# A change to a kernel

A Trainium2 kernel in Tile. Each change is traced through the code before it is run; then its result is given, and at the end why.

## The inputs

From the reference program:

~~~python
D_MODEL = 1024
BATCH = 1
SEQ = 1024
DEPTH = 1
HEAD_DIM = 64
D_MIX = 2 * D_MODEL
A_HEADS = D_MIX // 4 // HEAD_DIM
A_WIDTH = A_HEADS * HEAD_DIM
A_PATTERNS = ((128, 1), (512, 4), (2048, 16))
B_WIDTH = D_MIX // 2
B_HEADS = B_WIDTH // HEAD_DIM
B_GROUPS = 2
B_STATE = 128
B_CONV = 4
B_CHUNK = 128
C_HEADS = D_MIX // 4 // HEAD_DIM
C_KV_HEADS = 2
C_REP = C_HEADS // C_KV_HEADS
C_WIDTH = C_HEADS * HEAD_DIM
C_KV_WIDTH = C_KV_HEADS * HEAD_DIM
C_WINDOW = 128
BAND_BLOCK = 128
NORM_EPS = 1e-6
A_COLS = 4 * A_WIDTH
B_CONV_CH = B_WIDTH + 2 * B_GROUPS * B_STATE
B_COLS = B_WIDTH + B_CONV_CH + B_HEADS
C_COLS = 2 * C_WIDTH + 2 * C_KV_WIDTH
IN_COLS = A_COLS + B_COLS + C_COLS
kernel_name = "hymba_dilated_ssd_sinkswa_trunk"
_drawn_inputs = setup_inputs
def setup_inputs(seed: int = 0) -> dict:
    key = jax.random.key(seed)
    ks = jax.random.split(key, 16)
    f32 = jnp.float32
    x = jax.random.normal(ks[0], (BATCH, SEQ, D_MODEL), f32)
    c = jax.random.normal(ks[1], (BATCH, D_MODEL), f32)
    ada_w = jax.random.normal(ks[2], (DEPTH, D_MODEL, 3 * D_MODEL), f32) * (0.5 * D_MODEL ** -0.5)
    ada_b = jax.random.normal(ks[3], (DEPTH, 3 * D_MODEL), f32) * 0.02
    pre_norm_w = 1.0 + 0.02 * jax.random.normal(ks[4], (DEPTH, D_MODEL), f32)
    post_norm_w = 1.0 + 0.02 * jax.random.normal(ks[5], (DEPTH, D_MODEL), f32)
    w_in = jax.random.normal(ks[6], (DEPTH, D_MODEL, IN_COLS), f32) * D_MODEL ** -0.5
    conv_w = jax.random.normal(ks[7], (DEPTH, B_CONV, B_CONV_CH), f32) * B_CONV ** -0.5
    conv_b = 0.02 * jax.random.normal(ks[8], (DEPTH, B_CONV_CH), f32)
    dt0 = jnp.exp(jax.random.uniform(ks[9], (DEPTH, B_HEADS), f32,
                                     math.log(1e-3), math.log(1e-1)))
    dt_bias = dt0 + jnp.log(-jnp.expm1(-dt0))
    a_log = jnp.log(jax.random.uniform(ks[10], (DEPTH, B_HEADS), f32, 1.0, 16.0))
    d_skip = 1.0 + 0.02 * jax.random.normal(ks[11], (DEPTH, B_HEADS), f32)
    ssm_norm_w = 1.0 + 0.02 * jax.random.normal(ks[12], (DEPTH, B_WIDTH), f32)
    sinks = 0.5 * jax.random.normal(ks[13], (DEPTH, C_HEADS), f32)
    w_out = jax.random.normal(ks[14], (DEPTH, D_MIX, D_MODEL), f32) * D_MIX ** -0.5
    return {"x": x, "c": c, "ada_w": ada_w, "ada_b": ada_b, "pre_norm_w": pre_norm_w,
            "post_norm_w": post_norm_w, "w_in": w_in, "conv_w": conv_w, "conv_b": conv_b,
            "dt_bias": dt_bias, "a_log": a_log, "d_skip": d_skip, "ssm_norm_w": ssm_norm_w,
            "sinks": sinks, "w_out": w_out}
def setup_inputs(seed=0):
    import zlib
    import numpy as np
    out = dict(_drawn_inputs(seed))
    spreads = {}
    factors = {'pre_norm_w': 6.903,
     'post_norm_w': 22.452,
     'conv_b': 64.0,
     'd_skip': 200.0,
     'ssm_norm_w': 200.0,
     'sinks': 200.0}
    for name, (base, spread) in spreads.items():
        noise = np.random.default_rng([zlib.crc32(name.encode()), seed]).standard_normal(out[name].shape)
        drawn = base * np.exp(spread * noise) if base else spread * noise
        out[name] = __import__('jax').numpy.asarray(drawn.astype(out[name].dtype))
    for name, factor in factors.items():
        out[name] = (out[name] * factor).astype(out[name].dtype)
    return out
~~~

## The kernel

This version passes the check below.

~~~python
import math
from contextlib import ExitStack
import numpy as np
import concourse.bass as bass
import concourse.tile as tile
from concourse import bacc, bass_isa, mybir
from concourse.bass_utils import run_bass_kernel_spmd
from concourse.masks import make_identity
from concourse._compat import with_exitstack
F32 = mybir.dt.float32
F32R = mybir.dt.float32r
AF = mybir.ActivationFunctionType
ALU = mybir.AluOpType
PSUM = bass.MemoryType.PSUM
DRAM = bass.MemoryType.DRAM
P = 128
SEQ = 1024
DM = 1024
NT = SEQ // P
KT = DM // P
IN_COLS = 5904
QA, KA, VA, ZA = 0, 512, 1024, 1536
ZB, XS, BB, CB, DT = 2048, 3072, 4096, 4352, 4608
QC, ZC, KC, VC = 4624, 5136, 5648, 5776
NEG = -1.0e30
EPS = 1e-6
BLK = 192
NEAR_W, CLS_W = 256, 384
def shape_constants():
    p = np.arange(P)[:, None]
    d = np.arange(NEAR_W)[None, :] - p
    near = np.where((d >= 0) & (d <= 128), 0.0, NEG)
    mult = ((d >= 0) & (d <= 128)).astype(np.int64) + ((d >= 0) & (d <= 512) & (d % 4 == 0))
    cls = np.where(mult > 0, 8.0 * np.log(np.maximum(mult, 1)), NEG)
    tri = np.where(d[:, :P] >= 0, 1.0, 0.0)
    return np.concatenate([near, cls[:, :P], cls, tri], axis=1).astype(np.float32)
def fap(ap, off, dims):
    return bass.AP(tensor=ap.tensor, offset=ap.offset + off, ap=[list(ap.ap[0])] + [list(d) for d in dims])
def f32(ap):
    return ap.bitcast(F32)
@with_exitstack
def trunk_kernel(ctx: ExitStack, tc, x, c, ada_w, ada_b, pre_w, post_w, w_in, conv_w, conv_b,
                 dt_bias, a_log, d_skip, ssm_w, sinks, w_out, consts, out):
    nc = tc.nc
    pe, act, dve, pool = nc.tensor, nc.scalar, nc.vector, nc.gpsimd
    const = ctx.enter_context(tc.tile_pool(name="const", bufs=1))
    dram = ctx.enter_context(tc.tile_pool(name="dram", bufs=1, space=DRAM))
    pp = ctx.enter_context(tc.tile_pool(name="pp", bufs=4, space=PSUM))
    pa = ctx.enter_context(tc.tile_pool(name="pa", bufs=2, space=PSUM))
    def bank(tag="s"):
        if tag == "pp":
            t = pp.tile([P, 512], F32, tag="pp", name="pp")
        else:
            t = pa.tile([P, 512], F32, tag=tag, name="pa_" + tag)
        return t
    ident = const.tile([P, P], F32, name="ident")
    make_identity(nc, ident)
    ones = const.tile([P, P], F32, name="ones")
    dve.memset(ones, 1.0)
    zeros = const.tile([P, P], F32, name="zeros")
    dve.memset(zeros, 0.0)
    mhalf = const.tile([P, 1], F32, name="mhalf")
    dve.memset(mhalf, -0.5)
    tri = const.tile([P, P], F32, name="tri")
    y_dram = [dram.tile([P, SEQ], F32, name=f"y_dram{i}") for i in range(16)]
    z_dram = [dram.tile([P, SEQ], F32, name=f"z_dram{i}") for i in range(8)]
    v_dram = dram.tile([SEQ, 6 * BLK], F32, name="v_dram")
    l_dram = [dram.tile([2, SEQ], F32, name=f"l_dram{i}") for i in range(8)]
    m_dram = [dram.tile([2, SEQ], F32, name=f"m_dram{i}") for i in range(4)]
    r_dram = [dram.tile([2, SEQ], F32, name=f"r_dram{i}") for i in range(8)]
    ss_dram = [dram.tile([1, SEQ], F32, name=f"ss_dram{i}") for i in range(2)]
    rs_dram = [dram.tile([1, SEQ], F32, name=f"rs_dram{i}") for i in range(2)]
    at_dram = dram.tile([P, P], F32, name="at_dram")
    hpool_cm = tc.tile_pool(name="hpool", bufs=1)
    hpool = hpool_cm.__enter__()
    h_hi = [hpool.tile([P, SEQ], F32R, name=f"h_hi{i}") for i in range(KT)]
    h_lo = [hpool.tile([P, SEQ], F32R, name=f"h_lo{i}") for i in range(KT)]
    wpool_cm = tc.tile_pool(name="wpool", bufs=2)
    wpool = wpool_cm.__enter__()
    w_in_v = w_in[0].rearrange("(kt p) n -> p kt n", p=P)
    def load_w(col0, n):
        raw = wpool.tile([P, KT, P], F32, tag="w_raw", name="w_raw")
        hi = wpool.tile([P, KT, P], F32R, tag="w_hi", name="w_hi", bufs=3)
        lo = wpool.tile([P, KT, P], F32R, tag="w_lo", name="w_lo", bufs=3)
        nc.sync.dma_start(raw[:, :, :n], w_in_v[:, :, col0:col0 + n])
        act.copy(hi[:, :, :n], raw[:, :, :n])
        dve.tensor_tensor(lo[:, :, :n], raw[:, :, :n], f32(hi[:, :, :n]), op=ALU.subtract)
        return hi, lo
    def proj_step(ps, hi, lo, kt, halves=(0, 1)):
        for i, (w, h) in enumerate(((hi, h_hi), (hi, h_lo), (lo, h_hi))):
            for b in halves:
                pe.matmul(ps[b], w[:, kt, :], h[kt][:, b * 512:(b + 1) * 512],
                          start=(kt == 0 and i == 0), stop=(kt == KT - 1 and i == 2))
    def proj_t(col0):
        hi, lo = load_w(col0, P)
        ps = [bank("pp"), bank("pp")]
        for kt in range(KT):
            proj_step(ps, hi, lo, kt)
        return ps
    def proj_n(pieces, n, evac):
        tiles = []
        for k0 in range(0, KT, 3):
            nk = min(3, KT - k0)
            raw = wpool.tile([P, 3, 328], F32, tag="w_raw", name="wn_raw")
            o = 0
            for c0, m in pieces:
                nc.sync.dma_start(raw[:, :nk, o:o + m], w_in_v[:, k0:k0 + nk, c0:c0 + m])
                o += m
            hi = wpool.tile([P, 3, 328], F32R, tag="w_hi", name="wn_hi", bufs=3)
            act.copy(hi[:, :nk], raw[:, :nk])
            lo = wpool.tile([P, 3, 328], F32R, tag="w_lo", name="wn_lo", bufs=3)
            dve.tensor_tensor(lo[:, :nk], raw[:, :nk], f32(hi[:, :nk]), op=ALU.subtract)
            tiles.append((hi, lo))
        for tt in range(NT):
            ps = bank("pp")
            ts_ = slice(tt * P, (tt + 1) * P)
            for kt in range(KT):
                hi, lo = tiles[kt // 3]
                for i, (h, w) in enumerate(((h_hi, hi), (h_hi, lo), (h_lo, hi))):
                    pe.matmul(ps[:, :n], h[kt][:, ts_], w[:, kt % 3, :n],
                              start=(kt == 0 and i == 0), stop=(kt == KT - 1 and i == 2))
            evac(tt, ps)
            yield
    def row_bcast(ap, n):
        return bass.AP(tensor=ap.tensor, offset=ap.offset, ap=[[0, P], [1, n]])
    rows1 = const.tile([40, P], F32, name="rows1")
    nc.sync.dma_start(rows1[0:8, :], c.rearrange("o (t p) -> (o t) p", p=P))
    nc.gpsimd.dma_start(rows1[8:16, :], pre_w.rearrange("o (t p) -> (o t) p", p=P))
    nc.scalar.dma_start(rows1[16:40, :], ada_b.rearrange("o (t p) -> (o t) p", p=P))
    st_cm = tc.tile_pool(name="startup", bufs=1)
    st = st_cm.__enter__()
    x_v = x[0].rearrange("(tt p) d -> p tt d", p=P)
    x_sb = st.tile([P, NT, DM], F32, name="x_sb")
    ada_v = ada_w[0].rearrange("(kt p) n -> p kt n", p=P)
    def load_ada(j):
        t = st.tile([P, KT, 2, P], F32, tag="ada", name="ada_t", bufs=5)
        for part in range(2):
            nc.sync.dma_start(t[:, :, part, :], ada_v[:, :, part * DM + j * P:part * DM + (j + 1) * P])
        return t
    def load_x(tts):
        for tt in tts:
            nc.sync.dma_start(x_sb[:, tt, :], x_v[:, tt, :])
    first_cols = (BB, CB, XS)
    ada_t = [load_ada(0)]
    load_x(range(4))
    first_w = [load_w(first_cols[0], P)]
    ada_t.append(load_ada(1))
    first_w.append(load_w(first_cols[1], P))
    load_x(range(4, 8))
    for j in range(2, KT):
        ada_t.append(load_ada(j))
        if j == 3:
            first_w.append(load_w(first_cols[2], P))
    nc.sync.dma_start(tri, consts[:, NEAR_W + CLS_W:])
    rows2 = const.tile([68, P], F32, name="rows2")
    nc.sync.dma_start(rows2[0:48, :], conv_w[0].rearrange("k (t p) -> (k t) p", p=P))
    nc.sync.dma_start(rows2[48:60, :], conv_b.rearrange("o (t p) -> (o t) p", p=P))
    nc.sync.dma_start(rows2[60:68, :], ssm_w.rearrange("o (t p) -> (o t) p", p=P))
    dsk = const.tile([8, 2], F32, name="dsk")
    nc.sync.dma_start(dsk, d_skip.rearrange("o (t h) -> (o t) h", h=2))
    dtb = const.tile([P, 16], F32, name="dtb")
    nc.sync.dma_start(dtb, row_bcast(dt_bias, 16))
    aneg = const.tile([P, 16], F32, name="aneg")
    nc.sync.dma_start(aneg, row_bcast(a_log, 16))
    sink_b = const.tile([P, 8], F32, name="sink_b")
    nc.sync.dma_start(sink_b, row_bcast(sinks, 8))
    act.activation(mhalf[:, 0:1], mhalf[:, 0:1], AF.Copy)
    with tc.high_priority():
        ps_c = bank()
        pe.transpose(ps_c[:, :40], rows1, ident[:40, :40])
        cols1 = const.tile([P, 40], F32, name="cols1")
        dve.tensor_copy(cols1, ps_c[:, :40])
        c_th = st.tile([P, 8], F32, name="c_th")
        act.activation(c_th, cols1[:, 0:8], AF.Tanh, scale=0.5)
        dve.tensor_scalar(c_th, c_th, 1.0, 0.5, op0=ALU.add, op1=ALU.mult)
        c_act = const.tile([P, 8], F32, name="c_act")
        dve.tensor_tensor(c_act, c_th, cols1[:, 0:8], op=ALU.mult)
    pre_c = cols1[:, 8:16]
    shift_b = cols1[:, 16:24]
    scale_b1 = const.tile([P, 8], F32, name="scale_b1")
    dve.tensor_scalar(scale_b1, cols1[:, 24:32], 1.0, None, op0=ALU.add)
    ssq = st.tile([P, NT], F32, name="ssq")
    rstd = st.tile([P, NT], F32, name="rstd")
    def normalise(tt):
        sq_junk = st.tile([P, DM], F32, tag="sq_junk", name="sq_junk")
        act.activation(sq_junk, x_sb[:, tt, :], AF.Square, accum_out=ssq[:, tt:tt + 1])
        pool.tensor_scalar(rstd[:, tt:tt + 1], ssq[:, tt:tt + 1], 1.0 / DM, EPS, op0=ALU.mult, op1=ALU.add)
        pool.tensor_tensor(rstd[:, tt:tt + 1], rstd[:, tt:tt + 1], mhalf, op=ALU.pow)
        dve.tensor_scalar(x_sb[:, tt, :], x_sb[:, tt, :], rstd[:, tt:tt + 1], None, op0=ALU.mult)
    def modulation(j, n_pe=0):
        a_t = ada_t[j]
        acc = st.tile([P, 2 * P], F32, tag="ada_acc", name="ada_acc", bufs=2)
        dve.tensor_scalar(acc, a_t[:, 0], c_act[:, 0:1], None, op0=ALU.mult)
        for k in range(1, KT - n_pe):
            dve.scalar_tensor_tensor(acc, a_t[:, k], c_act[:, k:k + 1], acc, op0=ALU.mult, op1=ALU.add)
        ps_m = bank()
        for part in range(2):
            for k in range(KT - n_pe, KT):
                pe.matmul(ps_m[:, part:part + 1], a_t[:, k, part, :], c_act[:, k:k + 1],
                          start=(k == KT - n_pe), stop=False)
            pe.matmul(ps_m[:, part:part + 1], acc[:, part * P:(part + 1) * P], ones[:, 0:1],
                      start=(n_pe == 0), stop=True)
        sc = st.tile([P, 2], F32, tag="sc", name="sc", bufs=3)
        dve.tensor_scalar(sc[:, 0:1], ps_m[:, 0:1], shift_b[:, j:j + 1], None, op0=ALU.add)
        dve.tensor_scalar(sc[:, 1:2], ps_m[:, 1:2], scale_b1[:, j:j + 1], pre_c[:, j:j + 1],
                          op0=ALU.add, op1=ALU.mult)
        return sc
    def channels(j, b, sc):
        ps_t = bank()
        for i in range(4):
            pe.transpose(ps_t[:, i * P:(i + 1) * P], x_sb[:, b * 4 + i, j * P:(j + 1) * P], ident)
        hs = slice(b * 512, (b + 1) * 512)
        h_f = st.tile([P, 512], F32, tag="h_f", name="h_f", bufs=4)
        act.activation(h_hi[j][:, hs], ps_t, AF.Identity, bias=sc[:, 0:1], scale=sc[:, 1:2])
        act.activation(h_f, ps_t, AF.Identity, bias=sc[:, 0:1], scale=sc[:, 1:2])
        dve.tensor_tensor(h_lo[j][:, hs], h_f, f32(h_hi[j][:, hs]), op=ALU.subtract)
    first_ps = [[bank("pp"), bank("pp")], [bank("pp"), bank("pp")], [bank("o"), bank("o")]]
    def first_steps(j, halves, tiles):
        for n in tiles:
            proj_step(first_ps[n], *first_w[n], j, halves)
    scs = [modulation(0, 4)]
    for tt in range(4):
        normalise(tt)
    channels(0, 0, scs[0])
    scs.append(modulation(1, 4))
    first_steps(0, (0,), (0, 1))
    channels(1, 0, scs[1])
    for tt in range(4, 8):
        normalise(tt)
    channels(0, 1, scs[0])
    first_steps(1, (0,), (0, 1))
    channels(1, 1, scs[1])
    first_steps(0, (1,), (0, 1))
    for j in range(2, KT + 1):
        if j < KT:
            scs.append(modulation(j, 3 if j < 3 else 0))
            for b in range(2):
                channels(j, b, scs[j])
        if j == 2:
            first_steps(1, (1,), (0, 1))
        else:
            if j == 4:
                for k in range(3):
                    first_steps(k, (0, 1), (2,))
            first_steps(j - 1, (0, 1), (0, 1) if j < 4 else (0, 1, 2))
    st_cm.__exit__(None, None, None)
    bp_cm = tc.tile_pool(name="bpool", bufs=2)
    bp = bp_cm.__enter__()
    rows3 = bp.tile([8, P], F32, name="rows3", tag="rows3", bufs=1)
    dve.tensor_scalar(rows3.rearrange("t (h p) -> t h p", h=2), fap(dsk, 0, [[1, 2], [0, 64]]), 0.5, None,
                      op0=ALU.mult)
    ps_c = bank()
    pe.transpose(ps_c[:, 0:68], rows2, ident[:68, :68])
    pe.transpose(ps_c[:, 128:136], rows3, ident[:8, :8])
    cols2 = const.tile([P, 68], F32, name="cols2")
    act.copy(cols2, ps_c[:, 0:68])
    d_c = const.tile([P, 8], F32, name="d_c")
    act.copy(d_c, ps_c[:, 128:136])
    ssm_c = const.tile([P, 8], F32, name="ssm_c")
    dve.tensor_scalar(ssm_c, cols2[:, 60:68], 0.5, None, op0=ALU.mult)
    act.activation(aneg, aneg, AF.Exp)
    dve.tensor_scalar(aneg, aneg, -1.0, None, op0=ALU.mult)
    eps_c = const.tile([P, 1], F32, name="eps_c")
    dve.memset(eps_c, EPS)
    def conv_tile(ps, ct, dst):
        raw = bp.tile([P, SEQ + 4], F32, tag="conv_raw", name="conv_raw")
        acc = dst
        pool.memset(raw[:, 0:3], 0.0)
        for b in range(2):
            hs = slice(b * 512, (b + 1) * 512)
            act.copy(raw[:, 3 + b * 512:3 + (b + 1) * 512], ps[b])
            act.activation(acc[:, hs], ps[b], AF.Identity, bias=cols2[:, 48 + ct:49 + ct],
                           scale=cols2[:, 36 + ct:37 + ct])
        for k in (2, 1, 0):
            dve.scalar_tensor_tensor(acc, raw[:, k:k + SEQ], cols2[:, 12 * k + ct:12 * k + ct + 1], acc,
                                     op0=ALU.mult, op1=ALU.add)
        th = raw[:, 3:3 + SEQ]
        act.activation(th, acc, AF.Tanh, scale=0.5)
        dve.scalar_tensor_tensor(dst, th, 1.0, acc, op0=ALU.add, op1=ALU.mult)
    def gate_tile(pool_, tag, bufs, col0):
        ps = proj_t(col0)
        g = pool_.tile([P, SEQ], F32, tag=tag, name=tag, bufs=bufs)
        for b in range(2):
            hs = slice(b * 512, (b + 1) * 512)
            act.activation(g[:, hs], ps[b], AF.Tanh, scale=0.5)
            dve.scalar_tensor_tensor(g[:, hs], g[:, hs], 1.0, ps[b], op0=ALU.add, op1=ALU.mult)
        return g
    def conv_group(g, first=None):
        bt = bp.tile([P, SEQ], F32, tag="bc", name="bt", bufs=3)
        conv_tile(first[0] if first else proj_t(BB + g * P), 8 + g, bt)
        ct = bp.tile([P, SEQ], F32, tag="bc", name="ct", bufs=3)
        conv_tile(first[1] if first else proj_t(CB + g * P), 10 + g, ct)
        xs = []
        for i in range(4):
            xt = bp.tile([P, SEQ], F32, tag="xs", name="xs", bufs=5)
            conv_tile(first[2] if first and i == 0 else proj_t(XS + (4 * g + i) * P), 4 * g + i, xt)
            xs.append(xt)
        return bt, ct, xs
    grp0 = conv_group(0, first_ps)
    dt = const.tile([P, NT, 16], F32, name="dt")
    v_st1 = bp.tile([P, 632], F32, tag="v_st1", name="v_st1", bufs=1)
    pool.memset(v_st1, 1.0)
    def evac_n1(tt, ps):
        dve.tensor_copy(dt[:, tt, :], ps[:, 0:16])
        act.copy(fap(v_st1, 0, [[BLK, 2], [1, 64]]), fap(ps, 16, [[64, 2], [1, 64]]))
        act.copy(fap(v_st1, P, [[BLK, 2], [1, 64]]), fap(ps, 16, [[64, 2], [1, 64]]))
        act.copy(fap(v_st1, 2 * BLK, [[P, 2], [1, 64]]), fap(ps, 144, [[64, 2], [1, 64]]))
        act.copy(v_st1[:, 3 * BLK:3 * BLK + 56], ps[:, 272:328])
        nc.scalar.dma_start(v_dram[tt * P:(tt + 1) * P, 0:632], v_st1)
    for _ in proj_n([(DT, 16), (VC, P), (VA, 184)], 328, evac_n1):
        pass
    def small(name):
        t = bp.tile([P, NT, 16], F32, name=name, tag="sm_" + name, bufs=1)
        return t
    dve.tensor_tensor(dt, dt, fap(dtb, 0, [[0, NT], [1, 16]]), op=ALU.add)
    sp_u = small("sp_u")
    dve.scalar_tensor_tensor(sp_u, dt, -1.0, dt, op0=ALU.mult, op1=ALU.max)
    act.activation(sp_u, sp_u, AF.Exp, scale=-1.0)
    sp_z = small("sp_z")
    dve.tensor_scalar(sp_z, sp_u, 2.0, None, op0=ALU.add)
    dve.reciprocal(sp_z, sp_z)
    dve.tensor_tensor(sp_z, sp_z, sp_u, op=ALU.mult)
    sp_q = small("sp_q")
    dve.tensor_tensor(sp_q, sp_z, sp_z, op=ALU.mult)
    dve.tensor_scalar(sp_u, sp_q, 2.0 / 15.0, 2.0 / 13.0, op0=ALU.mult, op1=ALU.add)
    for n in (11, 9, 7, 5, 3, 1):
        dve.tensor_tensor(sp_u, sp_u, sp_q, op=ALU.mult)
        dve.tensor_scalar(sp_u, sp_u, 2.0 / n, None, op0=ALU.add)
    dve.tensor_tensor(sp_u, sp_u, sp_z, op=ALU.mult)
    dve.scalar_tensor_tensor(dt, dt, 0.0, sp_u, op0=ALU.max, op1=ALU.add)
    dta = small("dta")
    dve.tensor_tensor(dta, dt, fap(aneg, 0, [[0, NT], [1, 16]]), op=ALU.mult)
    dta_f = dta.rearrange("p t h -> p (t h)")
    acum = const.tile([P, NT, 16], F32, name="acum")
    acum_f = acum.rearrange("p t h -> p (t h)")
    ps_a = bank()
    pe.matmul(ps_a[:, 0:P], tri, dta_f, start=True, stop=True)
    act.copy(acum_f, ps_a[:, 0:P])
    ps_a2 = bank("o")
    pe.matmul(ps_a2[:, 0:P], ones, dta_f, start=True, stop=True)
    cd = const.tile([P, NT, 16], F32, name="cd")
    act.activation(cd.rearrange("p t h -> p (t h)"), ps_a2[:, 0:P], AF.Exp)
    dte = const.tile([P, NT, 16], F32, name="dte")
    dte_f = dte.rearrange("p t h -> p (t h)")
    dve.tensor_tensor(dte_f, ps_a2[:, 0:P], acum_f, op=ALU.subtract)
    act.activation(dte_f, dte_f, AF.Exp)
    dve.tensor_scalar(dt, dt, 0.125, None, op0=ALU.mult)
    dve.tensor_tensor(dte, dte, dt, op=ALU.mult)
    ps_a3 = bank()
    pe.transpose(ps_a3[:, 0:P], acum_f, ident)
    acum_t = bp.tile([P, P], F32, tag="acum_t", name="acum_t", bufs=1)
    act.copy(acum_t, ps_a3[:, 0:P])
    nc.sync.dma_start(at_dram, acum_t)
    def ssd_group(g, bt, ct, xs, fill):
        h0 = 8 * g
        bn = bp.tile([P, NT, P], F32, tag="bn", name="bn", bufs=1)
        for b in range(2):
            ps = bank()
            for i in range(4):
                pe.transpose(ps[:, i * P:(i + 1) * P], bt[:, (4 * b + i) * P:(4 * b + i + 1) * P], ident)
            act.copy(bn[:, 4 * b:4 * b + 4, :].rearrange("p t n -> p (t n)"), ps)
        h = bp.tile([P, 512], F32, tag="h", name="h", bufs=1)
        for ch in range(NT):
            cs = slice(ch * P, (ch + 1) * P)
            ab = bp.tile([P, 8, P], F32, tag="ab", name="ab", bufs=3)
            nc.sync.dma_start(ab.rearrange("p h l -> p (h l)"),
                              bass.AP(tensor=at_dram.tensor, offset=at_dram[ch * 16 + h0:ch * 16 + h0 + 1, :].offset,
                                      ap=[[0, P], [1, 8 * P]]))
            if ch:
                e = bp.tile([P, 4, P], F32, tag="e", name="e")
                for r in range(2):
                    act.activation(e[64 * r:64 * r + 64], fap(ab[64 * r:64 * r + 64], r * P, [[2 * P, 4], [1, P]]), AF.Exp)
            for i in range(8):
                dve.tensor_scalar(ab[:, i, :], ab[:, i, :], acum[:, ch, h0 + i:h0 + i + 1], 0.0,
                                  op0=ALU.subtract, op1=ALU.min)
            act.activation(ab, ab, AF.Exp)
            ps_g = bank()
            pe.matmul(ps_g[:, 0:P], bt[:, cs], ct[:, cs], start=True, stop=True)
            gm = bp.tile([P, P], F32, tag="gm", name="gm")
            dve.tensor_tensor(gm, ps_g[:, 0:P], tri, op=ALU.mult)
            dve.tensor_tensor(ab, ab, fap(gm, 0, [[0, 8], [1, P]]), op=ALU.mult)
            ps_x = bank("o")
            for i in range(4):
                pe.transpose(ps_x[:, i * P:(i + 1) * P], xs[i][:, cs], ident)
            ps_x8 = ps_x.rearrange("p (h d) -> p h d", h=8)
            xdt = bp.tile([P, 8, 64], F32, tag="xdt", name="xdt")
            dve.tensor_tensor(xdt, ps_x8, fap(dt, ch * 16 + h0, [[1, 8], [0, 64]]), op=ALU.mult)
            if ch < NT - 1:
                xde = bp.tile([P, 8, 64], F32, tag="xde", name="xde")
                dve.tensor_tensor(xde, ps_x8, fap(dte, ch * 16 + h0, [[1, 8], [0, 64]]), op=ALU.mult)
            ps_d = bank()
            for i in range(4):
                for r in range(2):
                    pe.matmul(ps_d[64 * r:64 * r + 64, i * P:(i + 1) * P], xdt[:, 2 * i + r, :], ab[:, 2 * i + r, :],
                              start=True, stop=True)
            if ch:
                ps_o = bank("o")
                for i in range(4):
                    pe.matmul(ps_o[:, i * P:(i + 1) * P], h[:, i * P:(i + 1) * P], ct[:, cs], start=True, stop=True)
                e_f = e.rearrange("p h l -> p (h l)")
                dve.tensor_tensor(e_f, ps_o, e_f, op=ALU.mult)
                dve.tensor_tensor(e_f, ps_d, e_f, op=ALU.add)
            for i in range(4):
                dve.scalar_tensor_tensor(xs[i][:, cs], xs[i][:, cs], d_c[:, 4 * g + i:4 * g + i + 1],
                                         e[:, i, :] if ch else ps_d[:, i * P:(i + 1) * P], op0=ALU.mult, op1=ALU.add)
            if ch < NT - 1:
                ps_s = bank()
                pe.matmul(ps_s, bn[:, ch, :], xde.rearrange("p h d -> p (h d)"), start=True, stop=True)
                if ch == 0:
                    dve.tensor_copy(h, ps_s)
                else:
                    h8 = h.rearrange("p (h d) -> p h d", h=8)
                    dve.tensor_tensor(h8, h8, fap(cd, ch * 16 + h0, [[1, 8], [0, 64]]), op=ALU.mult)
                    dve.tensor_tensor(h, h, ps_s, op=ALU.add)
            next(fill, None)
    def finish_group(g, xs):
        ssum = bp.tile([P, SEQ], F32, tag="ssum", name="ssum", bufs=1)
        for i in range(4):
            z2 = gate_tile(bp, "z2", 2, ZB + (4 * g + i) * P)
            dve.tensor_tensor(xs[i], xs[i], z2, op=ALU.mult)
            if i == 0:
                act.activation(ssum, xs[i], AF.Square)
            else:
                act.activation(z2, xs[i], AF.Square)
                pool.tensor_tensor(ssum, ssum, z2, op=ALU.add)
            nc.gpsimd.dma_start(y_dram[4 + 4 * g + i], xs[i])
        for b in range(2):
            hs = slice(b * 512, (b + 1) * 512)
            ps = bank()
            pe.matmul(ps[0:1, :], ones[:, 0:1], ssum[:, hs], start=True, stop=True)
            sr = bp.tile([1, 512], F32, tag="e", name="sr")
            act.copy(sr, ps[0:1, :])
            nc.scalar.dma_start(ss_dram[g][:, hs], sr)
        st8 = const.tile([P, 8], F32, name=f"st8_{g}")
        nc.sync.dma_start(st8, ss_dram[g].rearrange("o (p j) -> (o p) j", j=8))
        dve.tensor_scalar(st8, st8, 1.0 / (4 * 512), EPS, op0=ALU.mult, op1=ALU.add)
        pool.tensor_tensor(st8, st8, fap(mhalf, 0, [[0, 8]]), op=ALU.pow)
        nc.sync.dma_start(rs_dram[g].rearrange("o (p j) -> (o p) j", j=8), st8)
    v_st2 = bp.tile([P, 520], F32, tag="v_st2", name="v_st2", bufs=1)
    pool.memset(v_st2, 1.0)
    def evac_n2(tt, ps):
        act.copy(v_st2[:, 0:8], ps[:, 0:8])
        act.copy(v_st2[:, 72:136], ps[:, 8:72])
        for i in range(2):
            act.copy(fap(v_st2, 136 + BLK * i, [[P, 2], [1, 64]]), fap(ps, 72 + P * i, [[64, 2], [1, 64]]))
        nc.scalar.dma_start(v_dram[tt * P:(tt + 1) * P, 632:1152], v_st2)
    def z_tile(pool_, pr):
        g = gate_tile(pool_, "z2", 2, (ZA + pr * P) if pr < 4 else (ZC + (pr - 4) * P))
        nc.gpsimd.dma_start(z_dram[pr], g)
    def z_tiles(prs):
        for pr in prs:
            if pr is not None:
                z_tile(bp, pr)
            yield
    ssd_group(0, *grp0, proj_n([(VA + 184, 328)], 328, evac_n2))
    finish_group(0, grp0[2])
    grp1 = conv_group(1)
    ssd_group(1, *grp1, z_tiles([0, None, 1, None, 2, None, 3, None]))
    finish_group(1, grp1[2])
    bp_cm.__exit__(None, None, None)
    ap_cm = tc.tile_pool(name="apool", bufs=2)
    ap = ap_cm.__enter__()
    masks = ap.tile([P, NEAR_W + CLS_W], F32, tag="masks", name="masks", bufs=1)
    nc.sync.dma_start(masks, consts[:, 0:NEAR_W + CLS_W])
    sink8 = const.tile([P, 8], F32, name="sink8")
    dve.tensor_scalar(sink8, sink_b, 8.0, None, op0=ALU.mult)
    k_lo = []
    for d in (0, 64):
        kl = ap.tile([P, SEQ], F32R, tag=f"k_lo{d}", name=f"k_lo{d}", bufs=1)
        for i in range(8):
            dve.tensor_copy(kl[64 - d:128 - d, i * P:(i + 1) * P], zeros[64 - d:128 - d, :])
        k_lo.append(kl)
    def v_near(blk):
        v = ap.tile([P, NT, BLK], F32, tag="v", name="v_near", bufs=3)
        nc.sync.dma_start(v, v_dram.rearrange("(tt p) n -> p tt n", p=P)[:, :, blk * BLK:(blk + 1) * BLK])
        return v
    def v_class(blk):
        v = ap.tile([P, NT, BLK], F32, tag="v", name="v_class", bufs=3)
        src = v_dram.rearrange("(kb p r) n -> p kb r n", p=P, r=4)
        for kb in range(2):
            nc.sync.dma_start(v[:, 4 * kb:4 * kb + 4, :], src[:, kb, :, blk * BLK:(blk + 1) * BLK])
        return v
    def q_stack(ps, r, d):
        q = ap.tile([P, SEQ], F32R, tag="q_st", name="q_st", bufs=3)
        for b in range(2):
            hs = slice(b * 512, (b + 1) * 512)
            act.copy(q[d:d + 64, hs], ps[b][r:r + 64, :])
            dve.tensor_tensor(q[64 - d:128 - d, hs], ps[b][r:r + 64, :], f32(q[d:d + 64, hs]), op=ALU.subtract)
        return q
    def k_stacks(ps, d):
        kh = ap.tile([P, SEQ], F32R, tag="k_hi", name="k_hi")
        kl = k_lo[d // 64]
        for b in range(2):
            hs = slice(b * 512, (b + 1) * 512)
            act.copy(kh[d:d + 64, hs], ps[b][d:d + 64, :])
            act.copy(kh[64 - d:128 - d, hs], ps[b][d:d + 64, :])
            dve.tensor_tensor(kl[d:d + 64, hs], ps[b][d:d + 64, :], f32(kh[d:d + 64, hs]), op=ALU.subtract)
        return kh, kl
    def attn_scores(q, ks, near_only, sink=None):
        t = ap.tile([P, 27 * P], F32, tag="t", name="t")
        co = 15 * P
        def scores(dst, k_ap, q_ap):
            for i, k in enumerate(ks):
                pe.matmul(dst, k_ap(k), q_ap, start=(i == 0), stop=(i == 1))
        for kp in range(4):
            ps = bank()
            for i in range(2):
                kb = 2 * kp + i
                n = P if kb == 7 else 256
                scores(ps[:, 256 * i:256 * i + n], lambda k: k[:, kb * P:(kb + 1) * P], q[:, kb * P:kb * P + n])
            if kp < 3:
                dve.tensor_tensor(t[:, 512 * kp:512 * kp + 512], ps, fap(masks, 0, [[0, 2], [1, 256]]), op=ALU.add)
            else:
                dve.tensor_tensor(t[:, 1536:1792], ps[:, 0:256], masks[:, 0:256], op=ALU.add)
                dve.tensor_tensor(t[:, 1792:1920], ps[:, 256:384], masks[:, 0:P], op=ALU.add)
        if not near_only:
            for c_ in range(4):
                ps = bank()
                q_ap = fap(q, c_, [[4, 256]])
                for kb in range(2):
                    scores(ps[:, 256 - 256 * kb:512 - 256 * kb], lambda k: fap(k, 512 * kb + c_, [[4, P]]), q_ap)
                dve.tensor_tensor(t[:, co + CLS_W * c_:co + CLS_W * (c_ + 1)], ps[:, P:512],
                                  masks[:, NEAR_W:NEAR_W + CLS_W], op=ALU.add)
        mbs = []
        for b in range(2):
            mx = ap.tile([P, 512], F32, tag="mx", name="mx")
            mb = ap.tile([P, 512], F32, tag="mb", name="mb", bufs=3)
            prev, diag = (fap(t, P + 768 * b + P * i, [[256, 3 + b], [1, P]]) for i in range(2))
            mxn = mx if b else mx[:, P:512]
            if near_only:
                dve.scalar_tensor_tensor(mxn, prev, sink8[:, sink:sink + 1], diag, op0=ALU.max, op1=ALU.max)
                if b == 0:
                    dve.tensor_scalar(mx[:, 0:P], t[:, 0:P], sink8[:, sink:sink + 1], None, op0=ALU.max)
            else:
                dve.tensor_tensor(mxn, prev, diag, op=ALU.max)
                if b == 0:
                    dve.tensor_tensor(mx[:, P:512], mx[:, P:512], fap(t, co + P + 32, [[1, 96], [CLS_W, 4]]), op=ALU.max)
                    dve.tensor_tensor(mx[:, 0:P], t[:, 0:P], fap(t, co + P, [[1, 32], [CLS_W, 4]]), op=ALU.max)
                else:
                    dve.tensor_tensor(mx, mx, fap(t, co, [[1, P], [CLS_W, 4]]), op=ALU.max)
                    dve.tensor_tensor(mx, mx, fap(t, co + 256, [[1, P], [CLS_W, 4]]), op=ALU.max)
            pool.partition_all_reduce(mb, mx, P, bass_isa.ReduceOp.max)
            mbs.append(mb)
        return t, mbs
    def attn_values(t, mbs, r, vn, vc, o_dst, l_dst, m_dst=None):
        co = 15 * P
        for b, mb in enumerate(mbs):
            hs = slice(512 * b, 512 * b + 512)
            n_near = 3 + b
            if b == 0:
                dve.tensor_tensor(t[:, 0:P], t[:, 0:P], mb[:, 0:P], op=ALU.subtract)
            tv = fap(t, P + 768 * b, [[256, n_near], [P, 2], [1, P]])
            dve.tensor_tensor(tv, tv, fap(mb, 0 if b else P, [[P, n_near], [0, 2], [1, P]]), op=ALU.subtract)
            nv = t[:, 7 * P * b:(7 + 8 * b) * P]
            act.activation(nv, nv, AF.Exp, scale=0.125)
            if vc is not None:
                if b == 0:
                    tv = fap(t, co + P, [[CLS_W, 4], [1, P]])
                    mv = fap(mb, 0, [[1, 4], [4, P]])
                else:
                    tv = fap(t, co, [[CLS_W, 4], [256, 2], [1, P]])
                    mv = fap(mb, 0, [[1, 4], [0, 2], [4, P]])
                dve.tensor_tensor(tv, tv, mv, op=ALU.subtract)
                act.activation(tv, tv, AF.Exp, scale=0.125)
        for b, mb in enumerate(mbs):
            hs = slice(512 * b, 512 * b + 512)
            o_ps = bank("o")
            vs = slice(64 * r, 64 * r + 128)
            mm = []
            if b == 0:
                near = [(0, 0, 2), (1, 2, 2), (2, 4, 2), (3, 6, 1)]
            else:
                near = [(3, 7, 1), (4, 8, 2), (5, 10, 2), (6, 12, 2), (7, 14, 1)]
            for kb, blk, n in near:
                col = max(kb - 4 * b, 0)
                mm.append((o_ps[:, col * P:(col + n) * P], vn[:, kb, vs], t[:, blk * P:(blk + n) * P]))
            if vc is not None:
                for c_ in range(4):
                    for kb in range(1 + b):
                        off = co + CLS_W * c_ + (P + P * b if kb == 0 else 0)
                        mm.append((fap(o_ps, c_, [[4, P]]), vc[:, 4 * kb + c_, vs], t[:, off:off + P]))
            for i, (dst, st_, mv) in enumerate(mm):
                pe.matmul(dst, st_, mv, start=(i == 0), stop=(i == len(mm) - 1), skip_group_check=True)
            osb = ap.tile([P, 512], F32, tag="osb", name="osb")
            act.copy(osb, o_ps)
            nc.scalar.dma_start(o_dst[64 * r:64 * r + 64, hs], osb[64 * r:64 * r + 64])
            nc.scalar.dma_start(l_dst[r:r + 1, hs], osb[64 - 64 * r:65 - 64 * r])
            if m_dst is not None:
                nc.sync.dma_start(m_dst[r:r + 1, hs], mb[0:1])
    def rows8(d):
        return d.rearrange("h (p j) -> p h j", j=8)
    def denominators(pr, sink=None):
        lr = ap.tile([P, 2, 8], F32, tag="lr", name="lr")
        nc.sync.dma_start(lr, rows8(l_dram[pr]))
        if sink is not None:
            mr = ap.tile([P, 2, 8], F32, tag="mr", name="mr")
            nc.sync.dma_start(mr, rows8(m_dram[pr - 4]))
            dve.scalar_tensor_tensor(mr, mr, -0.125, fap(sink_b, sink, [[1, 2], [0, 8]]), op0=ALU.mult, op1=ALU.add)
            act.activation(mr, mr, AF.Exp)
            dve.tensor_tensor(lr, lr, mr, op=ALU.add)
        dve.tensor_scalar(lr, lr, 2.0, None, op0=ALU.mult)
        dve.reciprocal(lr, lr)
        nc.sync.dma_start(rows8(r_dram[pr]), lr)
    ps_k = proj_t(KC)
    k_c = [k_stacks(ps_k, 0), k_stacks(ps_k, 64)]
    pending = []
    gpw = const.tile([P, DM], F32, name="gpw")
    def out_gate(k):
        g_t = wpool.tile([P, DM], F32, tag="w_raw", name="g_t")
        if k < KT:
            nc.sync.dma_start(g_t, ada_v[:, k, 2 * DM:3 * DM])
            if k == 0:
                dve.tensor_scalar(gpw, g_t, c_act[:, 0:1], None, op0=ALU.mult)
            else:
                dve.scalar_tensor_tensor(gpw, g_t, c_act[:, k:k + 1], gpw, op0=ALU.mult, op1=ALU.add)
        elif k == KT:
            nc.sync.dma_start(g_t, bass.AP(tensor=ada_b.tensor, offset=ada_b[0:1, 2 * DM:].offset, ap=[[0, P], [1, DM]]))
            for b in range(2):
                hs = slice(b * 512, (b + 1) * 512)
                ps = bank()
                pe.matmul(ps, ones, gpw[:, hs], start=True, stop=True)
                dve.tensor_tensor(gpw[:, hs], ps, g_t[:, hs], op=ALU.add)
        else:
            nc.sync.dma_start(g_t, row_bcast(post_w, DM))
            dve.tensor_tensor(gpw, gpw, g_t, op=ALU.mult)
    late = []
    def finish_head():
        args, den = pending.pop(0)
        attn_values(*args)
        if late:
            denominators(*late.pop(0))
        if den:
            late.append(den)
    for pr in range(8):
        if pr < 4:
            kv = pr // 2
            if pr % 2 == 0:
                vn, vc = v_near(kv), None
            ps_q = proj_t(QC + pr * P)
        else:
            vn, vc = v_near(pr - 2), v_class(pr - 2)
            ps_k = proj_t(KA + (pr - 4) * P)
            k_a = [k_stacks(ps_k, 0), k_stacks(ps_k, 64)]
            ps_q = proj_t(QA + (pr - 4) * P)
        for r in range(2):
            if pr < 4:
                q = q_stack(ps_q, 64 * r, 64 * kv)
                t, mbs = attn_scores(q, k_c[kv], True, 2 * pr + r)
                args = (t, mbs, r, vn, None, y_dram[12 + pr], l_dram[4 + pr], m_dram[pr])
                den = (4 + pr, 2 * pr)
            else:
                q = q_stack(ps_q, 64 * r, 64 * r)
                t, mbs = attn_scores(q, k_a[r], False)
                args = (t, mbs, r, vn, vc, y_dram[pr - 4], l_dram[pr - 4])
                den = (pr - 4,)
            if pending:
                finish_head()
            pending.append((args, den if r else None))
            if r == 0 and pr % 2 == 1:
                z_tile(ap, 4 + pr // 2)
            if 2 <= 2 * pr + r < 12:
                out_gate(2 * pr + r - 2)
    finish_head()
    denominators(*late.pop(0))
    order = list(range(4, 12)) + list(range(12, 16)) + list(range(4))
    wo = {}
    def load_wo(pool_, kt, hi, lo):
        raw = pool_.tile([P, DM], F32, tag="w_raw", name="wo_raw")
        nc.sync.dma_start(raw, w_out[0][kt * P:(kt + 1) * P, :])
        act.copy(hi, raw)
        dve.tensor_tensor(lo, raw, f32(hi), op=ALU.subtract)
        wo[kt] = (hi, lo)
    def branch_rows(pool_, kt, c0, n):
        yr = pool_.tile([P, n], F32, tag="y_raw", name="y_raw", bufs=2 if pool_ is wpool else 4)
        nc.sync.dma_start(yr, y_dram[kt][:, c0:c0 + n])
        rr = pool_.tile([P, n], F32, tag="r_raw", name="r_raw", bufs=2 if pool_ is wpool else 3)
        if 4 <= kt < 12:
            src = rs_dram[(kt - 4) // 4][0:1, c0:c0 + n]
            nc.sync.dma_start(rr, bass.AP(tensor=src.tensor, offset=src.offset, ap=[[0, P], [1, n]]))
            dve.scalar_tensor_tensor(yr, yr, ssm_c[:, kt - 4:kt - 3], rr, op0=ALU.mult, op1=ALU.mult)
        else:
            pr = kt if kt < 4 else kt - 8
            zr = pool_.tile([P, n], F32, tag="z_raw", name="z_raw", bufs=3)
            nc.sync.dma_start(zr, z_dram[pr][:, c0:c0 + n])
            for h_ in range(2):
                src = r_dram[pr][h_:h_ + 1, c0:c0 + n]
                nc.sync.dma_start(rr[64 * h_:64 * h_ + 64], bass.AP(tensor=src.tensor, offset=src.offset, ap=[[0, 64], [1, n]]))
            dve.tensor_tensor(yr, yr, zr, op=ALU.mult)
            dve.tensor_tensor(yr, yr, rr, op=ALU.mult)
        yh = pool_.tile([P, n], F32R, tag="w_hi", name="y_hi", bufs=3)
        act.copy(yh, yr)
        yl = pool_.tile([P, n], F32R, tag="w_lo", name="y_lo", bufs=3)
        dve.tensor_tensor(yl, yr, f32(yh), op=ALU.subtract)
        return yh, yl
    def out_step(pool_, pss, t0, n):
        kt = order[n]
        yh, yl = branch_rows(pool_, kt, t0 * P, 256)
        hi, lo = wo[kt]
        for i in range(2):
            for b in range(2):
                hs = slice(b * 512, (b + 1) * 512)
                for m, (s_, w_) in enumerate(((yh, hi), (yh, lo), (yl, hi))):
                    pe.matmul(pss[i][b], s_[:, i * P:(i + 1) * P], w_[:, hs],
                              start=(n == 0 and m == 0), stop=(n == 15 and m == 2))
    for i in range(8):
        load_wo(wpool, order[i], h_hi[i], h_lo[i])
    ps01 = [[bank("pp"), bank("pp")] for _ in range(2)]
    for n in range(8):
        out_step(wpool, ps01, 0, n)
    ps23 = [[bank("s"), bank("o")] for _ in range(2)]
    for n in range(8):
        out_step(wpool, ps23, 2, n)
    ap_cm.__exit__(None, None, None)
    op_cm = tc.tile_pool(name="opool", bufs=2)
    op = op_cm.__enter__()
    for i in range(8, 16):
        hi = op.tile([P, DM], F32R, name=f"wo_hi{i}", bufs=1)
        lo = op.tile([P, DM], F32R, name=f"wo_lo{i}", bufs=1)
        load_wo(wpool, order[i], hi, lo)
    for n in range(8, 16):
        out_step(op, ps01, 0, n)
    def finish_rows(tt, ps):
        ysb = op.tile([P, DM], F32, tag="ysb", name="ysb")
        xr = op.tile([P, DM], F32, tag="xr", name="xr")
        nc.sync.dma_start(xr, x_v[:, tt, :])
        sq = op.tile([P, 2], F32, tag="sq", name="sq")
        for b in range(2):
            hs = slice(b * 512, (b + 1) * 512)
            act.activation(ysb[:, hs], ps[b], AF.Square, accum_out=sq[:, b:b + 1])
            dve.tensor_tensor(ysb[:, hs], ps[b], gpw[:, hs], op=ALU.mult)
        rs = op.tile([P, 1], F32, tag="rs", name="rs")
        pool.tensor_tensor(rs, sq[:, 0:1], sq[:, 1:2], op=ALU.add)
        pool.tensor_scalar(rs, rs, 1.0 / DM, EPS, op0=ALU.mult, op1=ALU.add)
        pool.tensor_tensor(rs, rs, mhalf, op=ALU.pow)
        dve.scalar_tensor_tensor(xr, ysb, rs, xr, op0=ALU.mult, op1=ALU.add)
        nc.scalar.dma_start(out[0][tt * P:(tt + 1) * P, :], xr)
    for n in range(8, 16):
        out_step(op, ps23, 2, n)
    for i in range(2):
        finish_rows(i, ps01[i])
    for i in range(2):
        finish_rows(2 + i, ps23[i])
    for t0 in (4, 6):
        pss = [[bank("pp"), bank("pp")] if t0 == 4 else [bank("s"), bank("o")] for _ in range(2)]
        for n in range(16):
            out_step(op, pss, t0, n)
        for i in range(2):
            finish_rows(t0 + i, pss[i])
    op_cm.__exit__(None, None, None)
    wpool_cm.__exit__(None, None, None)
    hpool_cm.__exit__(None, None, None)
def kernel(x, c, ada_w, ada_b, pre_norm_w, post_norm_w, w_in, conv_w, conv_b, dt_bias, a_log, d_skip,
           ssm_norm_w, sinks, w_out):
    arrays = {"x": x, "c": c, "ada_w": ada_w, "ada_b": ada_b, "pre_norm_w": pre_norm_w, "post_norm_w": post_norm_w,
              "w_in": w_in, "conv_w": conv_w, "conv_b": conv_b, "dt_bias": dt_bias, "a_log": a_log,
              "d_skip": d_skip, "ssm_norm_w": ssm_norm_w, "sinks": sinks, "w_out": w_out,
              "consts": shape_constants()}
    arrays = {n: np.ascontiguousarray(a) for n, a in arrays.items()}
    nc = bacc.Bacc("TRN2", target_bir_lowering=False, num_devices=1)
    aps = [nc.dram_tensor(n, a.shape, mybir.dt.from_np(a.dtype), kind="ExternalInput").ap() for n, a in arrays.items()]
    out = nc.dram_tensor("out", arrays["x"].shape, F32, kind="ExternalOutput").ap()
    with tile.TileContext(nc) as tc:
        trunk_kernel(tc, *aps, out)
    r = run_bass_kernel_spmd(nc, [arrays], core_ids=[0])
    return r.results[0]["out"]
~~~

## The check

Each version is built for the chip and then run in the instruction-level simulator with its race detector on. The run must end, and the outputs must be finite and agree with the reference within bounds. A version can fail by a data race, a semaphore race, a deadlock, NaN or inf, wrong values, a read of memory that it has not written, or a refusal by the build. The simulator fills memory that was never written with NaN and refuses most reads of bytes that still belong to an earlier tile. Tile gives a tile its slot at its first write; tiles of one tag take their slots in the order in which the code first writes them, while other ready work may be reordered; a deadlock over slots is found when the kernel is built. The race detector takes semaphore waits and drains, with what follows from them, as order. Queue order serves between TensorE's matmuls and transposes, except in the row-tile case below; on another engine it does not order a compute instruction's write after an earlier compute instruction's read, whatever the distance. It also counts as data races, when nothing orders them, two engines on one PSUM bank and 32-partition quadrant, reads included; two matmuls from different row tiles of one tiling mode into one bank and quadrant; and two Pool instructions in which different Q7 cores both read or both write the same 16 partitions, the cores being counted from each operand's start partition. A wait on an engine's compute instruction covers its earlier compute instructions. Most reads of SBUF or PSUM bytes last written under another tensor's name are refused, padding included.

## Change 1, to the kernel above

~~~diff
--- before.py
+++ after.py
@@ -26,6 +26,7 @@
 EPS = 1e-6
 BLK = 192
 NEAR_W, CLS_W = 256, 384
+N_RELU = 8
 def shape_constants():
     p = np.arange(P)[:, None]
     d = np.arange(NEAR_W)[None, :] - p
@@ -371,9 +372,14 @@
                 for r in range(2):
                     act.activation(e[64 * r:64 * r + 64], fap(ab[64 * r:64 * r + 64], r * P, [[2 * P, 4], [1, P]]), AF.Exp)
             for i in range(8):
-                dve.tensor_scalar(ab[:, i, :], ab[:, i, :], acum[:, ch, h0 + i:h0 + i + 1], 0.0,
-                                  op0=ALU.subtract, op1=ALU.min)
-            act.activation(ab, ab, AF.Exp)
+                a_col = acum[:, ch, h0 + i:h0 + i + 1]
+                if i < N_RELU:
+                    act.activation(ab[:, i, :], ab[:, i, :], AF.Relu, bias=a_col, scale=-1.0)
+                else:
+                    dve.tensor_scalar(ab[:, i, :], ab[:, i, :], a_col, 0.0, op0=ALU.subtract, op1=ALU.min)
+            act.activation(ab[:, 0:N_RELU], ab[:, 0:N_RELU], AF.Exp, scale=-1.0)
+            if N_RELU < 8:
+                act.activation(ab[:, N_RELU:8], ab[:, N_RELU:8], AF.Exp)
             ps_g = bank()
             pe.matmul(ps_g[:, 0:P], bt[:, cs], ct[:, cs], start=True, stop=True)
             gm = bp.tile([P, P], F32, tag="gm", name="gm")
@@ -452,10 +458,15 @@
             if pr is not None:
                 z_tile(bp, pr)
             yield
-    ssd_group(0, *grp0, proj_n([(VA + 184, 328)], 328, evac_n2))
+    def fill(*its):
+        its = list(its)
+        while its:
+            its = [it for it in its if next(it, its) is not its]
+            yield
+    ssd_group(0, *grp0, fill(proj_n([(VA + 184, 328)], 328, evac_n2), z_tiles([None, 0, None, 1, None, 2])))
     finish_group(0, grp0[2])
     grp1 = conv_group(1)
-    ssd_group(1, *grp1, z_tiles([0, None, 1, None, 2, None, 3, None]))
+    ssd_group(1, *grp1, z_tiles([3, None, 4, 5, None, 6, None, 7]))
     finish_group(1, grp1[2])
     bp_cm.__exit__(None, None, None)
     ap_cm = tc.tile_pool(name="apool", bufs=2)
@@ -471,11 +482,11 @@
             dve.tensor_copy(kl[64 - d:128 - d, i * P:(i + 1) * P], zeros[64 - d:128 - d, :])
         k_lo.append(kl)
     def v_near(blk):
-        v = ap.tile([P, NT, BLK], F32, tag="v", name="v_near", bufs=3)
+        v = ap.tile([P, NT, BLK], F32, tag="v", name="v_near", bufs=4)
         nc.sync.dma_start(v, v_dram.rearrange("(tt p) n -> p tt n", p=P)[:, :, blk * BLK:(blk + 1) * BLK])
         return v
     def v_class(blk):
-        v = ap.tile([P, NT, BLK], F32, tag="v", name="v_class", bufs=3)
+        v = ap.tile([P, NT, BLK], F32, tag="v", name="v_class", bufs=4)
         src = v_dram.rearrange("(kb p r) n -> p kb r n", p=P, r=4)
         for kb in range(2):
             nc.sync.dma_start(v[:, 4 * kb:4 * kb + 4, :], src[:, kb, :, blk * BLK:(blk + 1) * BLK])
@@ -601,9 +612,6 @@
         dve.tensor_scalar(lr, lr, 2.0, None, op0=ALU.mult)
         dve.reciprocal(lr, lr)
         nc.sync.dma_start(rows8(r_dram[pr]), lr)
-    ps_k = proj_t(KC)
-    k_c = [k_stacks(ps_k, 0), k_stacks(ps_k, 64)]
-    pending = []
     gpw = const.tile([P, DM], F32, name="gpw")
     def out_gate(k):
         g_t = wpool.tile([P, DM], F32, tag="w_raw", name="g_t")
@@ -624,43 +632,49 @@
             nc.sync.dma_start(g_t, row_bcast(post_w, DM))
             dve.tensor_tensor(gpw, gpw, g_t, op=ALU.mult)
     late = []
-    def finish_head():
-        args, den = pending.pop(0)
-        attn_values(*args)
+    def prep_q(pr):
+        ps = proj_t(QC + pr * P if pr < 4 else QA + (pr - 4) * P)
+        return [q_stack(ps, 64 * r, 64 * (pr // 2 if pr < 4 else r)) for r in range(2)]
+    def values(pr, r, t, mbs):
         if late:
             denominators(*late.pop(0))
-        if den:
-            late.append(den)
+        if pr < 4:
+            attn_values(t, mbs, r, vn, None, y_dram[12 + pr], l_dram[4 + pr], m_dram[pr])
+        else:
+            attn_values(t, mbs, r, vn, vc, y_dram[pr - 4], l_dram[pr - 4])
+        if r:
+            late.append((4 + pr, 2 * pr) if pr < 4 else (pr - 4,))
+    ps_k = proj_t(KC)
+    ks = [k_stacks(ps_k, 0), k_stacks(ps_k, 64)]
+    qs = prep_q(0)
+    vn, vc = v_near(0), None
+    last = None
     for pr in range(8):
-        if pr < 4:
-            kv = pr // 2
-            if pr % 2 == 0:
-                vn, vc = v_near(kv), None
-            ps_q = proj_t(QC + pr * P)
-        else:
-            vn, vc = v_near(pr - 2), v_class(pr - 2)
-            ps_k = proj_t(KA + (pr - 4) * P)
-            k_a = [k_stacks(ps_k, 0), k_stacks(ps_k, 64)]
-            ps_q = proj_t(QA + (pr - 4) * P)
         for r in range(2):
             if pr < 4:
-                q = q_stack(ps_q, 64 * r, 64 * kv)
-                t, mbs = attn_scores(q, k_c[kv], True, 2 * pr + r)
-                args = (t, mbs, r, vn, None, y_dram[12 + pr], l_dram[4 + pr], m_dram[pr])
-                den = (4 + pr, 2 * pr)
+                t, mbs = attn_scores(qs[r], ks[pr // 2], True, 2 * pr + r)
             else:
-                q = q_stack(ps_q, 64 * r, 64 * r)
-                t, mbs = attn_scores(q, k_a[r], False)
-                args = (t, mbs, r, vn, vc, y_dram[pr - 4], l_dram[pr - 4])
-                den = (pr - 4,)
-            if pending:
-                finish_head()
-            pending.append((args, den if r else None))
-            if r == 0 and pr % 2 == 1:
-                z_tile(ap, 4 + pr // 2)
+                t, mbs = attn_scores(qs[r], ks[r], False)
+            if r == 0:
+                if last:
+                    values(*last)
+                if pr >= 4:
+                    vn, vc = v_near(pr - 2), v_class(pr - 2)
+                elif pr == 2:
+                    vn = v_near(1)
+                if 3 <= pr < 7:
+                    ps_k = proj_t(KA + (pr - 3) * P)
+                    k0 = k_stacks(ps_k, 0)
+            else:
+                if 3 <= pr < 7:
+                    ks = [k0, k_stacks(ps_k, 64)]
+                if pr < 7:
+                    qs = prep_q(pr + 1)
+                values(*last)
+            last = (pr, r, t, mbs)
             if 2 <= 2 * pr + r < 12:
                 out_gate(2 * pr + r - 2)
-    finish_head()
+    values(*last)
     denominators(*late.pop(0))
     order = list(range(4, 12)) + list(range(12, 16)) + list(range(4))
     wo = {}
~~~

### Trace

1. Hunks in order.
- `N_RELU = 8`.
- `ssd_group`: the DVE subtract/min on `ab` becomes eight ScalarE `Relu` calls with `bias=a_col` from `acum`, then `Exp` with `scale=-1.0`.
- `fill`: group 0 interleaves `proj_n` with z tiles 0 to 2, and group 1 runs z tiles 3 to 7. Touches tags `w_raw`, `w_hi`, `w_lo`, `pp`, bpool `z2`, and `z_dram`.
- Tag `v`: bufs 3 to 4.
- `ps_k`, `k_c` and `pending` are removed; `prep_q`, `values` and a new attention loop are added. Touches `q_st` (3 slots), `k_hi` (2), the single tiles `k_lo`, `t` (2), `mb` (3), `pp` (4). `z_tile(ap, ...)` is gone.

2. Relu arithmetic. The old value is exp(min(ab − a, 0)). The new one is relu(a − ab) = −min(ab − a, 0), and `Exp` with scale −1 gives the same value. `a_col` is a [128,1] fp32 SBUF operand, and the Trainium skill page "ScalarE: Activation LUTs" allows a per-partition pointer as bias. `acum` is written by `act.copy(acum_f, ...)` before `ssd_group` runs. The earlier `Exp` into `e` reads `ab` on ScalarE and the Relu overwrites it on the same engine; queue order alone would not cover this write after read. The dependency is on the tile `ab`, and Tile generates the wait. `ab[:, 0:N_RELU]` is the whole tile, and the `N_RELU < 8` branch is dead. This hunk is sound.

3. `fill` mechanics. `next(it, its) is not its` evaluates against the old list, which serves as the sentinel. Both generators yield `None`, so each stays until it is exhausted. `ssd_group` calls `next(fill, None)` once per chunk, 8 times.
- Call 1: `proj_n` loads its weights and does tt=0; the z list gives `None`.
- Call 2: tt=1, then `z_tile(bp, 0)`.
- Call 4: tt=3, then z tile 1.
- Call 6: tt=5, then z tile 2.
- Call 7: tt=6, and the z generator drops out.
- Call 8: tt=7.

All eight tt and all eight z tiles (3 to 7 in group 1) are traced, so `v_dram` and `z_dram` are covered.

4. Slots of `w_hi` and `w_lo` in group 0. `proj_n` loops `for k0 in range(0, KT, 3)`, with k0 = 0, 3, 6. Each trip takes `wpool.tile([P, 3, 328], F32R, tag="w_hi", name="wn_hi", bufs=3)` and the matching `w_lo`. That makes three live tiles per tag, which is every slot. Each tt reads all three through `hi, lo = tiles[kt // 3]` for kt 0..7, so none is released until the matmuls of tt=7 finish. In the passing version nothing between calls 1 and 8 touched these tags, and the next user was `gate_tile` in `finish_group`.

5. After the change, call 2 reaches `z_tile`, `gate_tile`, `proj_t` and `load_w`, which does `act.copy(hi[:, :, :n], raw[:, :, :n])` into a fourth `w_hi` tile. That tile gets a slot only after tt=7. Is that a cycle, or only a delay? It is a cycle only if tt=7 depends on something behind the z tile. Since other ready work may be reordered, code order alone does not give the dependency; it has to be found, for instance, in a tag order.

6. Tag `pp`, 4 slots. First writes in code order are: tt0, tt1, z0a, z0b (from `ps = [bank("pp"), bank("pp")]`), tt2, tt3, z1a, z1b, tt4, tt5, z2a, z2b, tt6, tt7. Tiles of one tag are first written in the order the code writes them. So the first matmul of tt2 into its `pp` tile comes after the first write of z0a. That write is `pe.matmul(ps[b], w[:, kt, :], ...)` with `w = hi`, the fourth `w_hi` tile. The chain runs:
- z0a's write needs z0's `hi`;
- z0's `hi` needs a free `w_hi` slot;
- a free slot needs tt2..tt7 to finish reading `wn_hi`;
- tt2 needs its `pp` tile written after z0a.

The circle closes. Free `pp` slots do not break it, because the order within the tag binds. No line widens the tag: both `load_w` and `proj_n` give `bufs=3`. `w_lo` has the same shortage of slots. This is a deadlock over slots, certain on every schedule, and it is found when the kernel is built.

7. Group 1's `z_tiles([3, None, 4, 5, None, 6, None, 7])` runs with no `proj_n` open. Each `load_w` tile is freed after its own `proj_t`, and `z2` (2 slots) is freed by the DMA to `z_dram`. No cycle arises there.

8. Space. The apool gains one `v` slot, 8·192·4 = 6144 bytes per partition. It loses `z2`, 2·4096 = 8192 bytes, because `z_tile(ap, ...)` is removed. The net change is −2048 bytes, and PSUM tags are unchanged, so a refusal for space is not expected.

9. Late binding of `vn` and `vc` in `values`.
- At r=0, `values(*last)` for (pr−1, 1) runs before `vn` is reassigned and sees the old block.
- At r=1, `values` for (pr, 0) sees the new block.
- At pr=2, (1,1) uses `v_near(0)`, then `vn = v_near(1)`.
- At pr=4, (3,1) uses `v_near(1)`, then blocks 2 are loaded.
- The final call (7,1) uses block 5.

All of these match the old indices.

10. Keys. At pr=3, r=0 the scores use `ks[1]` (`k_lo[1]`). Then `k0 = k_stacks(ps_k, 0)` overwrites `k_lo[0]` and needs a `k_hi` slot. `ks[0]` was last read at pr=1, so its slot is free. At r=1 the scores read `ks[1]` first, and then the second stack takes that slot. For pr=4..6, r=0 reads `ks[0]` before `k0` replaces it, and r=1 does the same with `ks[1]`. The column `KA + (pr - 3) * P` gives blocks 0..3 for pairs 4..7, which is correct.

11. `q_st` and `pp` in attention. `prep_q(pr + 1)` follows the r=1 scores, so both old q tiles are already consumed. `ps_k` holds two `pp` banks until the second `k_stacks`, and `prep_q` takes the other two. `t` has one pending tile plus one new, equal to its 2 slots. `mb` needs four against 3 slots; the fourth waits on `values(*last)`, whose work does not depend on it, so this is a delay only.

12. Denominators. `values(pr, 1)` appends the entry, and the next `values` pops it, after both rows of `l_dram` are written. After the loop, `values(7,1)` finds `late` empty, since (6,1)'s entry was popped at (7,0). It appends `(3,)`, which the last line pops.

13. Weighing. The Relu rewrite, the space and the attention reordering all close. The interleave of z tiles inside the open `proj_n` asks for a fourth `w_hi` and `w_lo` slot, while the order of `pp` puts tt2..tt7 behind that z tile. The forecast is a slot deadlock reported at build time, before any simulation.

Verdict before the run: it deadlocks (chance of passing: 4 in 100).

### Result

The version deadlocked.

~~~text
DeadlockException: Deadlock detected!
Tile conv_raw_2606 (needed by I-2607, InstMemset from kernel.py::269) is waiting for a slot of tag 'conv_raw' (without tag= or offset=, a tile's tag is its name) of pool 'bpool' (bufs=2); all of that tag's slots are held by conv_raw_2470, conv_raw_2538.
Tile w_hi_1467 (needed by I-1470, InstTensorCopy from kernel.py::87) is waiting for a slot of tag 'w_hi' (without tag= or offset=, a tile's tag is its name) of pool 'wpool' (bufs=3); all of that tag's slots are held by wn_hi_1338, wn_hi_1344, wn_hi_1350.
Tile w_raw_1918 (needed by I-1921, InstDMACopy from kernel.py::86) is waiting for a slot of tag 'w_raw' (without tag= or offset=, a tile's tag is its name) of pool 'wpool' (bufs=2); all of that tag's slots are held by w_raw_1466, w_raw_1692.
Tile ab_3104 (needed by I-3105, InstDMACopy from kernel.py::367) is waiting for a slot of tag 'ab' (without tag= or offset=, a tile's tag is its name) of pool 'bpool' (bufs=3); all of that tag's slots are held by ab_2835, ab_2938, ab_2990.
If the tiles on a line above must be live at the same time, raise bufs= for their tag or give some of them another tag.
  line 776, in kernel: with tile.TileContext(nc) as tc:
~~~

## Trying a fix

Steps 4 to 6 found this: w_hi_1467 is the copy in load_w for z tile 0, and wn_hi_1338, wn_hi_1344 and wn_hi_1350 are the three open proj_n tiles. The repair must trace all eight tt before any z tile takes w_hi, w_lo or pp.

~~~diff
--- before.py
+++ after.py
@@ -464,5 +464,6 @@
             its = [it for it in its if next(it, its) is not its]
             yield
-    ssd_group(0, *grp0, fill(proj_n([(VA + 184, 328)], 328, evac_n2), z_tiles([None, 0, None, 1, None, 2])))
+    pn = proj_n([(VA + 184, 328)], 328, evac_n2)
+    ssd_group(0, *grp0, fill(pn, pn, z_tiles([None, None, None, None, 0, 1, 2])))
     finish_group(0, grp0[2])
     grp1 = conv_group(1)
~~~

Listing pn twice advances it twice per chunk, so tt0 to tt7 fall in calls 1 to 4 and z tiles 0 to 2 in calls 5 to 7. No pp tile of proj_n then stands behind a z tile, and three weight slots suffice. No tile or byte is added, whereas a fourth slot in w_hi and w_lo would cost 8192 bytes per partition. The remaining risk is an attention fault that the deadlock hid; its slot orders look acyclic. Chance of passing: 88 in 100.

The patched version passed the check.

The run confirms that tracing tt=0 to 7 in calls 1 to 4 removes the deadlock, and that no attention fault was hidden; the patched version was not run on a chip. This cures the fault but gives up interleaving z tiles 0 to 2 with an open `proj_n`. Two corrections: `w_hi_1467` is the waiting tile, the copy is I-1470; "must trace" is too strong, since a fourth slot per tag would also break the cycle, its space untested.

## Why change 1 failed

The check's own rule decides the case: tiles of one tag are first written in the order in which the code writes them. Applied to `pp`, it puts the remaining tt behind z tile 0. 

The kernel before the change had the same `proj_n` and was safe, because the next `load_w` came in `finish_group`, after tt=7.

On a chip. The build stops while the instructions are being ordered, so no program exists and nothing reaches a chip.

The trace in hindsight. Steps 4 to 6 decided it. The `pp` link and the `w_lo` shortage rest on the tag-order rule and the code; the message prints neither.

Step 1 is false in one word: "`ps_k`, `k_c` and `pending` are removed". `ps_k = proj_t(KC)` is moved below `values`. Nothing depended on it.

The recounts hold: z tiles at calls 2, 4, 6; 6144 − 8192 = −2048 bytes.

Step 2 rested on Tile generating the same-engine wait on `ab`. The patched version keeps the Relu lines, the group 1 list and the new attention loop. It passed with all of them together, for the simulator only, and no run tested one alone.

To carry over. When work is interleaved into a generator that holds tiles across its yields, count those held tiles against the tag's `bufs`. If the inserted work needs more slots than are left, check whether the order of another shared tag, here `pp`, or a data dependence puts the generator's remaining steps behind it.
